# Two modulated layers with windowed attention, Hyena convolution and feed-forward

A Trainium2 kernel in Tile, and a series of changes to it. Each change is traced through the code, then its result is given.

The kernel keeps 640 tokens, 128 of context and 512 latent, as columns of `x`, and works in two column chunks `CSL[0]` (0:320) and `CSL[1]` (320:640). Matmul operands are split into a high and a low part, such as `xh` and `xl`, and three products per block accumulate in PSUM before the scalar and vector engines take the result out. In `attention`, `values` fills slots 0, 1, 2, 3 and 5 of `vh` and `vl`, `values_load` fills slot 4 from the cache, and `weigh` multiplies the turned probabilities with the slots that `CHUNK` names. In `hyena`, `spread` puts the projected columns into sequence order through `grid`, the convolutions run, and `collect` puts the result back into token columns. Waits between engines follow from the reads and writes in the order in which the code issues them, while `tick()` and `settle()` decide where the steps of a pending layer norm stand in that order.

## The inputs

The reference program's inputs, by name, type and shape:

~~~text
x_prompt: float32 [1, 128, 1024]
x_sample: float32 [1, 512, 1024]
cache_k: float32 [1, 1, 128, 16, 64]
cache_v: float32 [1, 1, 128, 16, 64]
c: float32 [1, 1024]
c_ctx: float32 [1024]
mod_w: float32 [2, 1024, 9216]
mod_b: float32 [2, 9216]
ln_g: float32 [2, 3, 1024]
ln_b: float32 [2, 3, 1024]
ffn_w_in: float32 [2, 2, 1024, 5632]
ffn_w_out: float32 [2, 2, 2816, 1024]
attn_w_qkv: float32 [1, 1024, 3072]
attn_w_o: float32 [1, 1024, 1024]
attn_rpb: float32 [1, 16, 15, 31]
hy_w_in: float32 [1, 1024, 3072]
hy_conv_w: float32 [1, 3, 3072]
hy_conv_b: float32 [1, 3072]
hy_f_w1: float32 [1, 33, 64]
hy_f_b1: float32 [1, 64]
hy_f_freq1: float32 [1, 64]
hy_f_w2: float32 [1, 64, 64]
hy_f_b2: float32 [1, 64]
hy_f_freq2: float32 [1, 64]
hy_f_w3: float32 [1, 64, 4096]
hy_f_b3: float32 [1, 4096]
hy_bias: float32 [1, 2, 1024]
hy_w_out: float32 [1, 1024, 1024]
~~~

## The kernel

This version passes the check below. Parts that the changes do not touch are left out, as marked.

~~~python
import math
from contextlib import ExitStack
import numpy as np
import concourse.bass as bass
import concourse.tile as tile
from concourse import mybir
from concourse.bass_isa import ReduceOp
from concourse.masks import make_identity
from concourse._compat import with_exitstack
F32 = mybir.dt.float32
F32R = mybir.dt.float32r
AF = mybir.ActivationFunctionType
ALU = mybir.AluOpType
AX = mybir.AxisListType
PSUM = bass.MemoryType.PSUM
P = 128
D = 1024
KD = D // P
CTX = 128
LAT = 512
T = CTX + LAT
CH = T // 2
FF = 2816
NF = FF // P
GROUPS = ((0, 6), (6, 12), (12, 17), (17, 22))
HEADS = 16
HD = 64
GRID_W = 64
ROWS = LAT // GRID_W
ALPHA = math.sqrt(2.0)
EPS = 1e-5
NEG = -1e30
KEY0 = (0, 64, 192, 320)
NKEY = (192, 256, 256, 192)
UW = T + 4
C0 = 1
L0 = 131
NRAW = 4
NUNIT = 10
NHID = 6
SKEW = 7
NPLAIN = (2, 3, 3, 3)
TICK_OUT = (1, 3, 4, 5)
TICK_IN = (1, 3, 4, 6)
TICK_MIX = (2, 6, 8, 10)
XLOAD = 3
SFILL = (2, 5, 4, 4, 4, 4, 3, 0, 0)
NSUM_FFN = 7
NSUM_MIX = 6
NFILL_A = 6
NFILL_B = 2
FILL = (1, 1, 1, 1, 1, 1)
NSUM = 2
NL = (12, 12, 12, 9)
LOUT = (1, 1)
LLAST = 0
OPOOL = 3
NBIAS = 6
NAHEAD = 2
NQK = 2
NS = 4
NP = 2
NMOD = 8
BAHEAD = 3
SAHEAD = 1
WORK = ((1, 1), (1, 1), (1, 1), (1, 1), (1, 1), (1, 1), (1, 1), (1, 1))
NFILL_C = 1
NFILL_D = 4
HFILL0 = 2
HFILL = ((0, 1), (1, 0), (1, 1), (2, 0), (2, 1), (3, 0))
XPOOL = ((), ())
XDVE = (tuple(range(8)), (2, 5))
MPOOL = (2, 5, 7)
LAG = 2
T1, T2, T4 = (0, 1), (2, 3), (4, 5)
GTYPE_P = (0, 1, 1, 0)
GTYPE_M = (1, 0, 0, 1)
# ... lines 78 to 82 left out
):
    nc = tc.nc
    te, act, dve, pool, sp = nc.tensor, nc.scalar, nc.vector, nc.gpsimd, nc.sync
    def pin(ins):
        return tc.keep_in_program_order(ins)
    class InOrder:
        def __init__(self, engine):
            self.engine = engine
        def __getattr__(self, name):
            call = getattr(self.engine, name)
            return lambda *args, **kw: pin(call(*args, **kw))
    const = ctx.enter_context(tc.tile_pool(name="const", bufs=1))
    res = ctx.enter_context(tc.tile_pool(name="res", bufs=1))
    wp = ctx.enter_context(tc.tile_pool(name="wp", bufs=1))
    tp = ctx.enter_context(tc.tile_pool(name="tp", bufs=6))
    sm = ctx.enter_context(tc.tile_pool(name="sm", bufs=2))
    pmm = ctx.enter_context(tc.tile_pool(name="pmm", bufs=2, space=PSUM))
    pmd = ctx.enter_context(tc.tile_pool(name="pmd", bufs=1, space=PSUM))
    dr = ctx.enter_context(tc.tile_pool(name="dr", bufs=1, space=bass.MemoryType.DRAM))
    def tmp(name, cols=T, parts=P, dt=F32):
        t = tp.tile([P, UW], F32, tag="t", name=name)
        return t[:parts, :cols]
    def mm_bank(name):
        return pmm.tile([P, 512], F32, tag="mm", name=name)
    def md_bank(name):
        return pmd.tile([P, 512], F32, tag="md", name=name)
    ident = const.tile([P, P], F32, name="ident")
    make_identity(nc, ident)
    mean_w = const.tile([P, P], F32, name="mean_w")
    dve.memset(mean_w, 1.0 / D)
    qmask = const.tile([P, 4], F32, name="qmask")
# ... lines 114 to 116 left out
    fold = const.tile([P, 32], F32, name="fold")
    dve.tensor_reduce(fold, ident.rearrange("p (q o) -> p o q", q=4), axis=AX.X, op=ALU.add)
    def load_const(name, shape):
        t = const.tile(list(shape), F32, name=name)
        act.dma_start(out=t, in_=a[name])
        return t
    cond = const.tile([P, KD, 2], F32, name="cond")
    act.dma_start(out=cond, in_=a["cond"])
    conds = const.tile([P, KD, 32], F32, name="conds")
    dve.memset(conds, 0.0)
    act.activation(conds[:, :, 0:2], cond, AF.Silu)
    raws = [wp.tile([P, 1024], F32, name=f"raw{i}") for i in range(NRAW)]
    ring = [[wp.tile([P, 1024], F32R, name=f"w{h}{i}") for h in ("h", "l")] for i in range(3)]
# ... lines 130 to 132 left out
    def raw_next():
        t = raws[at["raw"] % len(raws)]
        at["raw"] += 1
        return t
    def split(pair, src, eng=None):
        act.copy(pair[0], src)
        (eng or dve).tensor_tensor(pair[1], src, pair[0], ALU.subtract)
    def raw_load(src, n=1024):
        raw = raw_next()[:, :n]
        sp.dma_start(out=raw, in_=src)
        return raw
    def wload(src):
        raw = raw_load(src)
        pair = ring[at["w"] % 3]
        at["w"] += 1
        split(pair, raw)
        return pair
# ... lines 150 to 157 left out
    def prefetch(*keys):
        for key in keys:
            fetched[key] = raw_load(a[key[0]][key[1:]])
    def ahead(keys):
        for key in keys:
            early[key] = wload(a[key[0]][key[1:]])
    def halves(pair):
        return [[t[:, 512 * i:512 * i + 512] for t in pair] for i in range(2)]
    def unit():
        u = units[at["u"] % len(units)]
        at["u"] += 1
        return u
    def uload(src, n=1024, eng=None):
        raw = raw_load(src, n)
        out = []
# ... lines 173 to 177 left out
    def uget(key):
        if key in early_u:
            return early_u.pop(key)
        return halves(early.pop(key)) if key in early else uload(a[key[0]][key[1:]])
    def ahead_u(keys):
        for key in keys:
            early_u[key] = uload(a[key[0]][key[1:]])
    mods = [const.tile([P, 72, 2], F32, name=f"mods{l}") for l in range(2)]
    drv = const.tile([P, 6, 3, KD, 2], F32, name="drv")
# ... lines 187 to 201 left out
    def mod_finish(l, blk, sb):
# ... lines 203 to 205 left out
        red = sm.tile([P, 2, 2], F32, tag="modred", name=f"mrd{l}_{blk}")
# ... lines 207 to 210 left out
    def mod_products(raw, acc, t, g0):
        for z in range(2):
            junk = mm_bank("junk")[:, :256]
            for g in range(2):
                dve.scalar_tensor_tensor(junk, raw[:, 256 * g:256 * g + 256], 1.0, condw[0][:, z], ALU.mult, ALU.mult,
                                         accum_out=acc[:, g0 + g, t, z:z + 1])
    def mod_fold(l, blk, acc):
        ps = md_bank(f"mps{l}_{blk}")[:, 0:4]
        for g in range(4):
            te.matmul(ps[32 * g:32 * g + 32], fold, acc[:, g].rearrange("p t z -> p (t z)"), start=True, stop=True)
        ms = mods[l][:, 2 * blk:2 * blk + 2, :]
        dve.tensor_tensor(ms, ps.rearrange("p (t z) -> p t z", t=2),
                          modb[:, l, 2 * blk:2 * blk + 2].unsqueeze(2).broadcast_to([P, 2, 2]), ALU.add)
    def mod_lanes(n, half):
# ... lines 225 to 227 left out
        for _ in range(n):
# ... lines 229 to 239 left out
            acc = sm.tile([P, 4, 2, 2], F32, tag="modacc", name=f"macc{l}_{blk}")
# ... lines 241 to 254 left out
    def mod_vec(l, v):
        return mods[l][:, v * KD:(v + 1) * KD, :]
# ... lines 257 to 269 left out
    def mod_gate(l, j):
        st = 3 * l + j
        f = (0.5 if j != 1 else 1.0) / ALPHA
        dve.tensor_scalar(drv[:, st, 2], mod_vec(l, 3 * j + 2), f, None, ALU.mult)
    x = res.tile([P, KD, T], F32, name="x")
    xh = res.tile([P, KD, T], F32R, name="xh")
    xl = res.tile([P, KD, T], F32R, name="xl")
# ... lines 277 to 279 left out
    def fill_after():
        while fill and fill[0][0] == "then":
            fill.pop(0)[1]()
# ... lines 283 to 290 left out
    def run_fill(n=1):
        for _ in range(2 * n):
            fill_step()
    CSL = (slice(0, CH), slice(CH, T))
    SEG = (((slice(0, CTX), 1), (slice(CTX, CH), 0)), ((slice(CH, T), 0),))
    def gemm(ps, wh, wl, rows, cols, kh, kl):
        n = len(rows)
        for i, k in enumerate(rows):
            te.matmul(ps, wh[:, i, cols], kh(k), start=(i == 0), stop=False)
            te.matmul(ps, wh[:, i, cols], kl(k), start=False, stop=False)
            te.matmul(ps, wl[:, i, cols], kh(k), start=False, stop=(i == n - 1))
            if n == KD and i % 4 == 3:
                tick()
    s1t = [res.tile([P, CH], F32, name=f"s1_{c}") for c in range(2)]
    def residual(ps, dt, c, st, nsum=0):
# ... lines 306 to 309 left out
        if 0 < dt < nsum:
            prev = x[:, 0, CSL[c]] if dt == 1 else s1t[c]
            pool.tensor_tensor(s1t[c], x[:, dt, CSL[c]], prev, ALU.add)
    def mod_apply(dst, dt, c, st):
        for sl, z in SEG[c]:
            o = slice(sl.start - CSL[c].start, sl.stop - CSL[c].start)
            act.activation(dst[:, o], x[:, dt, sl], AF.Identity, bias=drv[:, st, 1, dt, z:z + 1],
                           scale=drv[:, st, 0, dt, z:z + 1])
    kept_xm = {}
    def pair_tmp(name):
        t = tmp(name, 2 * CH)
        return t[:, 0:CH], t[:, CH:2 * CH]
    def modulate(dt, c, st):
        modulate_out(dt, c, modulate_in(dt, c, st))
# ... lines 324 to 332 left out
    def modulate_out(dt, c, xm):
        if dt in XDVE[c]:
            dve.tensor_copy(xh[:, dt, CSL[c]], xm)
        else:
            act.copy(xh[:, dt, CSL[c]], xm)
        eng = pool if dt in XPOOL[c] else dve
        eng.tensor_tensor(xl[:, dt, CSL[c]], xm, xh[:, dt, CSL[c]], ALU.subtract)
    def sqrt_ready(src):
        warm = sm.tile([P, 1], F32, tag="warm", name="warm")
        act.activation(warm, src[:, 0:1], AF.Sqrt, bias=eps_t, scale=0.0)
    QC = CH // 4
    def norm_steps(c, st, bank, nsum):
# ... lines 345 to 369 left out
        rq = sm.tile([P, QC], F32, tag="rq", name=f"rq{st}_{c}", bufs=1)
# ... lines 371 to 393 left out
    class LayerNorm:
        def __init__(self, c, st, bank, nsum, ticks):
            self.gen, self.ticks, self.n = norm_steps(c, st, bank, nsum), list(ticks), 0
        def tick(self):
            self.n += 1
            while self.ticks and self.n >= self.ticks[0]:
                self.ticks.pop(0)
                next(self.gen, None)
        def finish(self):
            for _ in self.gen:
                pass
            self.ticks = []
    pending = []
    def tick():
        for ln in pending:
            ln.tick()
    def settle():
        while pending:
            pending.pop(0).finish()
    def rescale(st, part=range(2 * KD)):
        for i in part:
            dt, sl = i % KD, CSL[i // KD]
            pool.tensor_scalar(x[:, dt, sl], x[:, dt, sl], lng[:, st, dt:dt + 1], lnb[:, st, dt:dt + 1],
                               ALU.mult, ALU.add)
    def xkh(c):
        return lambda k: xh[:, k, CSL[c]]
    def xkl(c):
        return lambda k: xl[:, k, CSL[c]]
    def ffn_scope(n):
        es = ExitStack()
        hp = es.enter_context(tc.tile_pool(name=f"hid{n}", bufs=1))
        pf = es.enter_context(tc.tile_pool(name=f"pf{n}", bufs=5, space=PSUM))
        units.extend(u for pair in ring for u in halves(pair))
        units.extend([hp.tile([P, 512], F32R, name=f"x{h}{i}_{n}") for h in ("h", "l")] for i in range(NUNIT - 6))
        cw = hp.tile([P, 2, 256], F32, name=f"condw{n}")
# ... lines 429 to 433 left out
        tt.extend(hp.tile([P, 4, CH], F32R, name=f"t{i}_{n}") for i in range(6))
        at["u"] = 6
        def close():
            units.clear()
            tt.clear()
            condw.clear()
            at["w"] = 0
        es.callback(close)
        def fbank(name):
            return pf.tile([P, 512], F32, tag="f", name=name)[:, :CH]
        return es, hp, fbank
    FIRST = ((0, 0), (0, 1), (1, 0))
    def ffn_keys(l, j):
        idx = 2 * l + (0 if j == 0 else 1)
        return [("win", idx, f, z) for f, z in FIRST]
    def block(us, i):
        return [t[:, (i % 4) * P:(i % 4 + 1) * P] for t in us[i // 4]]
# ... lines 451 to 475 left out
    def combine_rest(thirds):
        for k, t3 in enumerate(thirds):
            split((xh[:, k, CSL[1]], xl[:, k, CSL[1]]), t3)
    def ffn(l, j, hp, fbank, following):
        idx = 2 * l + (0 if j == 0 else 1)
        st = 3 * l + j
        def xb(dts, c):
            return [(xh[:, k, CSL[c]], xl[:, k, CSL[c]]) for k in dts]
        def tb(t):
            return [(tt[t[0]][:, k], tt[t[1]][:, k]) for k in range(4)]
        plain, lanes = {}, mod_lanes(NL[idx], lambda name: hp.tile([P, 512], F32, tag="s", name=name, bufs=NSUM))
        for g0, g1 in GROUPS:
            nf = g1 - g0
            hh = [hp.tile([P, T], F32R, tag="hh", name=f"hh{idx}_{f}", bufs=NHID) for f in range(g0, g1)]
            hl = [hp.tile([P, T], F32R, tag="hl", name=f"hl{idx}_{f}", bufs=NHID) for f in range(g0, g1)]
            def hidden(f, c, sg, up, eng):
                eng.tensor_tensor(sg, sg, up, ALU.mult)
                split([t[f - g0][:, CSL[c]] for t in (hh, hl)], sg)
# ... lines 494 to 504 left out
            def do_fast(f):
# ... lines 506 to 508 left out
                s1, s2, s3, s4 = [hp.tile([P, 512], F32, tag="s", name=f"s{idx}_{f}_{i}", bufs=NSUM) for i in range(4)]
# ... lines 510 to 597 left out
    def project_load(name, i):
        return [u for h in range(2) for u in halves(wget((name, i, h)))]
    def project(ws, pairs, st, name, bank, nsum=0, nfill=0):
        def one(dt, c):
            b = bank(f"{name}_{dt}_{c}")[:, :CH]
            for k in range(2):
                product(b, ws, 8 * (dt // 4) + 4 * k + dt % 4, [pairs[k][c]], first=(k == 0), last=(k == 1))
            residual(b, dt, c, st, nsum)
# ... lines 606 to 622 left out
    def kept(i):
        return [(xh[:, 2 * i + c, CSL[1]], xl[:, 2 * i + c, CSL[1]]) for c in range(2)]
    def attention():
        st = 1
        with tc.tile_pool(name="at", bufs=1) as ap_, tc.tile_pool(name="psc", bufs=2, space=PSUM) as psc, \
                tc.tile_pool(name="ptp", bufs=2, space=PSUM) as ptp, \
                tc.tile_pool(name="ppv", bufs=1, space=PSUM) as ppv:
            vh = [ap_.tile([P, 6, 256], F32R, name=f"vh{i}") for i in range(2)]
            vl = [ap_.tile([P, 6, 256], F32R, name=f"vl{i}") for i in range(2)]
            biases = [ap_.tile([P, P + 256], F32, name=f"bias{i}") for i in range(NBIAS)]
            for b in biases:
                pool.memset(b[:, 0:P], 0.0)
            def sc_bank(name):
                return psc.tile([P, 512], F32, tag="sc", name=name)
            def tp_bank(name):
                return ptp.tile([P, 512], F32, tag="tp", name=name)
            HR = [slice(HD * e, HD * e + HD) for e in range(2)]
            keys = []
            for n, i in [("wv", 0), ("wqk", 0), ("wqk", 1), ("wv", 1), ("wqk", 2), ("wqk", 3), ("wo", 0), ("wqk", 4),
                         ("wv", 2), ("wqk", 5), ("wo", 1), ("wqk", 6), ("wv", 3), ("wqk", 7), ("wo", 2)]:
                keys += [(n, i, h) for h in range(2)]
            def fetch(key):
                assert keys[0] == key, (keys[0], key)
                pair = wget(keys.pop(0))
                for k in keys[:NAHEAD]:
                    if k not in fetched and k not in early:
                        prefetch(k)
                return pair
            def values_load(g):
                wv = [[t.rearrange("p (k n) -> p k n", k=4) for t in fetch(("wv", g, h))] for h in range(2)]
                cvr = tmp(f"cvr{g}", 256)
                sp.dma_start(out=cvr, in_=a["cv"][:, g * 256:(g + 1) * 256])
                act.copy(vh[g % 2][:, 4], cvr)
                dve.tensor_tensor(vl[g % 2][:, 4], cvr, vh[g % 2][:, 4], ALU.subtract)
                return wv
            def values(g, wv, slot):
                vhg, vlg = vh[g % 2][:, slot], vl[g % 2][:, slot]
                b = mm_bank(f"v{g}_{slot}")
                if slot == 3:
                    spans = [(slice(CTX, CTX + HD), slice(0, 256)), (slice(T - HD, T), slice(256, 512))]
                else:
                    s0 = 0 if slot == 5 else CTX + HD + P * slot
                    spans = [(slice(s0, s0 + P), slice(0, 256))]
                for toks, cols in spans:
                    o = b[0:toks.stop - toks.start, cols]
                    for k in range(KD):
                        whk, wlk = [w[:, k % 4, :] for w in wv[k // 4]]
                        te.matmul(o, xh[:, k, toks], whk, start=(k == 0), stop=False)
                        te.matmul(o, xh[:, k, toks], wlk, start=False, stop=False)
                        te.matmul(o, xl[:, k, toks], whk, start=False, stop=(k == KD - 1))
                        if k % 4 == 3:
                            tick()
                if slot == 3:
                    for i in range(2):
                        split((vhg[HR[i]], vlg[HR[i]]), b[0:HD, 256 * i:256 * i + 256])
                    return
                b = b[:, :256]
                if slot == 5:
                    vc = tmp(f"vc{g}", 256)
                    act.copy(vc, b)
                    sp.dma_start(out=a["nv"][:, g * 256:(g + 1) * 256], in_=vc)
                split((vhg, vlg), b)
            qk = {}
            def qk_slab(pr, z):
                wh, wl = [t.rearrange("p (k n) -> p k n", n=P) for t in fetch(("wqk", pr, z))]
                qk[(pr, z)] = [ap_.tile([P, T], F32R, tag=f"qk{z}{e}", name=f"qk{z}{e}{pr}", bufs=NQK) for e in "hl"]
                return wh, wl
            def qk_gemm(pr, z, c, w):
                th, tl = qk[(pr, z)]
                s = 0.125 if z == 0 else 1.0
                b = mm_bank(f"qk{pr}_{z}_{c}")[:, :CH]
                gemm(b, w[0], w[1], range(KD), slice(0, P), xkh(c), xkl(c))
                act.activation(th[:, CSL[c]], b, AF.Copy, scale=s)
                dve.scalar_tensor_tensor(tl[:, CSL[c]], b, s, th[:, CSL[c]], ALU.mult, ALU.subtract)
                if z == 1 and c == 0:
                    rc = tmp(f"rc{pr}", P)
                    act.copy(rc, b[:, 0:CTX])
                    sp.dma_start(out=a["nk"][pr], in_=rc)
            def keys_queries(pr):
                for z in range(2):
                    w = qk_slab(pr, z)
                    for c in range(2):
                        qk_gemm(pr, z, c, w)
                        yield
            def group_values(g):
                wv = values_load(g)
                for slot in (5, 0, 3, 1, 2):
                    values(g, wv, slot)
                    yield
            cached = {}
            def cache_keys(pr):
                ckr = tmp(f"ckr{pr}", P)
                sp.dma_start(out=ckr, in_=a["ckT"][pr])
                pair = [ap_.tile([P, P], F32R, tag=f"ck{e}", name=f"ck{e}{pr}", bufs=2) for e in "hl"]
                split(pair, ckr)
                cached[pr] = pair
            nb = [0]
            held = {}
            def bias_load(pr, t):
                for e in range(2):
                    b = biases[nb[0] % NBIAS]
                    nb[0] += 1
                    sp.dma_start(out=b[:, P:P + NKEY[t]], in_=a["rpbx"][2 * pr + e, :, t, 0:NKEY[t]])
                    held[(pr, t, e)] = b
            state = {}
            def scores(pr, t):
# ... lines 729 to 745 left out
                S = [ap_.tile([P, P + 256], F32, tag="S", name=f"S{nm}_{e}", bufs=NS)[:, :w] for e in range(2)]
                mx, ng, su = [sm.tile([P, 2], F32, tag=f"sm{i}", name=f"sm{i}_{nm}", bufs=4) for i in range(3)]
# ... lines 748 to 758 left out
            CHUNK = (((0, 4, 0), (192, 0, 0), (128, 3, 1)), ((0, 4, 0), (128, 0, 0), (256, 1, 0)),
                     ((0, 4, 0), (128, 1, 0), (256, 2, 0)), ((0, 4, 0), (128, 2, 0), (192, 3, 2)), ((0, 5, 0),))
            ROWS_OF = (slice(0, P), slice(0, HD), slice(HD, P))
            def turn(pr, t):
                S, w = state.pop((pr, t))
                nm = f"{pr}_{t}"
                p = [ap_.tile([P, 3, 2, P], F32R, tag=f"p{f}", name=f"p{f}{nm}", bufs=NP) for f in "hl"]
# ... lines 766 to 775 left out
            def destination(pr):
                if pr >= 6:
                    return kept(pr - 6)
                oh = ap_.tile([P, T], F32R, tag="oh", name=f"oh{pr}", bufs=2)
                ol_ = ap_.tile([P, T], F32R, tag="ol", name=f"ol{pr}", bufs=2)
                return [(oh[:, CSL[c]], ol_[:, CSL[c]]) for c in range(2)]
            def weigh(pr, t):
                p = state.pop((pr, t))
                g, pi = pr // 2, pr % 2
                vhg, vlg = vh[g % 2], vl[g % 2]
                if t == 4:
                    dst = tp_bank(f"pvc{pr}")[:, 0:2 * P]
                else:
                    if t % 2 == 0:
                        outs[pr] = ppv.tile([P, 512], F32, tag="pv", name=f"pv{pr}_{t}")
                    dst = outs[pr][:, t % 2 * 2 * P:(t % 2 + 1) * 2 * P]
                n = len(CHUNK[t])
                for i, (_, slot, rows) in enumerate(CHUNK[t]):
                    r = ROWS_OF[rows]
                    for f in range(3):
                        v = (vhg, vhg, vlg)[f][r, slot, P * pi:P * pi + P]
                        te.matmul(dst, v, p[f % 2][r, i].rearrange("p e q -> p (e q)"),
                                  start=(i == 0 and f == 0), stop=(i == n - 1 and f == 2))
                if t in (1, 3, 4):
                    collect(pr, t, dst if t == 4 else outs.pop(pr))
            def collect(pr, t, bank):
                if pr not in dsts:
# ... lines 803 to 807 left out
                for e in range(2):
                    r = HR[e]
                    if t == 4:
                        pieces = [(0, slice(0, CTX), bank[r, e * P:(e + 1) * P])]
                    else:
                        src = bank[r].rearrange("p (t e q) -> p t e q", t=2, e=2)[:, :, e]
                        if t == 3:
                            pieces = [(1, slice(CH - 256, CH), src)]
                        else:
                            pieces = [(0, slice(CTX, 256), src[:, 0]), (0, slice(256, CH), src[:, 1, 0:HD]),
                                      (1, slice(0, HD), src[:, 1, HD:P])]
                    for c, cols, s_ in pieces:
                        pair = [x_[r, cols] for x_ in d[c]]
                        if len(s_.shape) == 3:
                            pair = [x_.rearrange("p (t q) -> p t q", t=2) for x_ in pair]
                        split(pair, s_)
            def wo_part(g):
                ws = [u for h in range(2) for u in halves(fetch(("wo", g, h)))]
                pairs = opairs[2 * g:2 * g + 2]
                for dt in range(KD):
                    for c in range(2):
                        b = mm_bank(f"wo{g}_{dt}_{c}")[:, :CH]
                        for k in range(2):
                            product(b, ws, 8 * (dt // 4) + 4 * k + dt % 4, [pairs[k][c]], first=(k == 0), last=(k == 1))
                        residual(b, dt, c, st)
                    if dt % 2:
                        yield
            def mods():
                for _ in range(NMOD):
                    fill_step()
                    yield
            zeros = biases[0]
            def drain(it, n=100):
                for _ in range(n):
                    if next(it, it) is it:
                        return
            wv = values_load(0)
            values(0, wv, 5)
            values(0, wv, 0)
            w0 = qk_slab(0, 0)
            qk_gemm(0, 0, 0, w0)
            settle()
            for slot in (3, 1, 2):
                values(0, wv, slot)
            qk_gemm(0, 0, 1, w0)
            w1 = qk_slab(0, 1)
# ... lines 854 to 870 left out
            NU = len(units_)
# ... lines 872 to 878 left out
            def bias_ahead(i):
                if i < NU and units_[i][1] < 4:
                    bias_load(*units_[i])
# ... lines 882 to 892 left out
                def some(n):
                    while n > 0 and current:
                        if next(current[0], current) is current:
                            current.pop(0)
                        else:
                            n -= 1
# ... lines 899 to 916 left out
    kspec = dr.tile([2, 4, 5, P, 512], F32, name="kspec")
    def filters(consts):
        xw = x.rearrange("p k t -> p (k t)")
        raws.extend(xw[:, 1024 * i:1024 * i + 1024] for i in range(5))
        TWO_PI = 2.0 * math.pi
# ... lines 922 to 924 left out
        MAGIC = 12582912.0
        PI_LO = 3.1415925
        with tc.tile_pool(name="fl", bufs=1) as fl, tc.tile_pool(name="fps", bufs=3, space=PSUM) as fps, \
                tc.tile_pool(name="sps", bufs=2, space=PSUM) as sps:
            zT = tmp("zT", T, 33)
            sp.dma_start(out=zT, in_=a["zT"])
            fv = fl.tile([P, 4 + HD], F32, name="fv")
            sp.dma_start(out=fv, in_=a["fvec"])
            w1 = fl.tile([33, HD], F32, name="w1")
            sp.dma_start(out=w1, in_=a["f_w1"])
            tneg = fl.tile([P, 5], F32, name="tneg")
# ... lines 936 to 941 left out
            hidh = fl.tile([97, T], F32R, name="hidh")
            hidl = fl.tile([97, T], F32R, name="hidl")
            ehx = fl.tile([P, 6, 2, 256], F32R, name="ehx")
            elx = fl.tile([P, 6, 2, 256], F32R, name="elx")
            wE = [fl.tile([97, 256], F32, name=f"wE{i}") for i in range(2)]
# ... lines 947 to 952 left out
            def sbank(name):
                return sps.tile([P, 512], F32, tag="sp", name=name)
            def v2(t):
                return t.rearrange("p (z c) -> p z c", z=2)
            def prepare_load(it):
                pr, o = its[it]
                if o == 0:
                    dl = fl.tile([P, 256], F32, tag="dl", name=f"dl{pr}")
                    sp.dma_start(out=dl, in_=a["delta"][:, pr * 256:(pr + 1) * 256].broadcast_to([P, 256]))
                    dls[pr] = dl
                w3 = fl.tile([65, 2, 256], F32, tag="w3", name=f"w3_{pr}_{o}", bufs=2)
                sp.dma_start(out=w3, in_=a["w3"][o, pr])
                w3s[it] = w3
            def prepare(it):
# ... lines 967 to 969 left out
                if o == 0:
                    dec = fl.tile([P, 5, 256], F32, tag="dec", name=f"dec{pr}", bufs=2)
# ... lines 972 to 976 left out
                wo_ = fl.tile([65, 256], F32, tag="wo", name=f"wo_{pr}_{o}")
# ... lines 978 to 983 left out
                for nm, w, kk_ in (("e", we, 97), ("o", wo_, 65)):
                    wh = fl.tile([kk_, 256], F32R, tag=f"fw{nm}h", name=f"fw{nm}h{pr}_{o}", bufs=2)
                    wl = fl.tile([kk_, 256], F32R, tag=f"fw{nm}l", name=f"fw{nm}l{pr}_{o}", bufs=2)
                    split((wh, wl), w)
                    wsp[it].append((wh, wl, kk_))
            def taps(it, t5):
                pr, o = its[it]
                ps = v2(fps.tile([P, 512], F32, tag="fp", name=f"ft{pr}_{o}_{t5}"))
# ... lines 992 to 1006 left out
                eh[(it, t5)], el[(it, t5)] = h_, l_
            def spectra(it, ps, bn, ts, cols):
                n = len(ts)
                for z, bb in enumerate(bn):
# ... lines 1011 to 1017 left out
            def spectrum(it):
# ... lines 1019 to 1025 left out
                for kt in range(2):
# ... lines 1027 to 1034 left out
                    ks = fl.tile([P, 2, 512], F32, tag="ks", name=f"ks{pr}_{o}_{kt}", bufs=2)
# ... lines 1036 to 1043 left out
            for nm, shp in (("fcc", [P, 1, 128]), ("fsc", [P, 1, 128]), ("fc", [P, 4, 256]), ("fs", [P, 4, 256])):
                for h in ("h", "l"):
                    t = fl.tile(shp, F32R, name=nm + h)
# ... lines 1047 to 1053 left out
            kk = tmp("kk", CH)
            def sine(dst, u, ps, b, f):
                dve.tensor_scalar(u, ps, b, f, ALU.add, ALU.mult)
                dve.tensor_scalar(kk, u, 1.0 / TWO_PI, MAGIC, ALU.mult, ALU.add)
# ... lines 1058 to 1064 left out
            ps = fps.tile([P, 512], F32, tag="fp", name="fmlp1")[:, :CH]
# ... lines 1066 to 1068 left out
            ps = fps.tile([P, 512], F32, tag="fp", name="fmlp2")[:, :CH]
# ... lines 1070 to 1097 left out
    def hyena():
        st = 4
        with tc.tile_pool(name="hy", bufs=1) as hy, tc.tile_pool(name="ptr", bufs=1, space=PSUM) as ptr, \
                tc.tile_pool(name="pfw", bufs=2, space=PSUM) as pfw, \
                tc.tile_pool(name="piv", bufs=2, space=PSUM) as piv:
            G = {}
            for ty in range(2):
                for par in range(2):
                    for h in ("h", "l"):
                        t = hy.tile([P, 3 + par, P], F32R, name=f"g{ty}{par}{h}")
# ... lines 1108 to 1110 left out
            for ty in range(2):
                t = hy.tile([HD, P], F32, name=f"bc{ty}")
                sp.dma_start(out=t, in_=a[f"bc{ty}"])
                t2 = hy.tile([P, HD], F32, name=f"ib{ty}")
                sp.dma_start(out=t2, in_=a[f"ib{ty}"])
                bc.append((t, t2))
            U = [hy.tile([P, UW], F32, name="U0")]
            Y = [hy.tile([P, UW], F32, name="Y0")]
# ... lines 1119 to 1122 left out
            V = slice(1, 643)
            def fw(t):
                return t[:, L0:L0 + 256].rearrange("p (i q) -> p q i", q=2)
            def bw(t):
                return t[:, L0 + 511:L0 + 255:-1].rearrange("p (i q) -> p q i", q=2)
            def grid(t):
                return t[:, L0:L0 + LAT].rearrange("p (r m j) -> p m r j", m=8, j=8)
            def hy_bank(name):
                return piv.tile([P, 512], F32, tag="iv", name=name)
            parts, done = {}, [0]
            def input_stream():
                todo = [(pr, part, h) for pr in range(4) for part in range(3) for h in range(2)]
                def weights(item):
                    pr, part, h = item
                    return [t.rearrange("p (k n) -> p k n", n=P) for t in wget(("hyin", 2 * pr + h, part))]
                def chunk(item, c, w, bank):
                    pr, part, h = item
                    b = bank(f"hy{part * 8 + 2 * pr + h}_{c}")[:, :CH]
                    gemm(b, w[0], w[1], range(KD), slice(0, P), xkh(c), xkl(c))
                    return b
                def spread(c, b):
                    u = U[0]
                    if c == 0:
                        act.copy(u[:, C0:C0 + CTX], b[:, 0:CTX])
                    lsl = b[:, CTX:CH] if c == 0 else b
                    act.copy(grid(u)[:, 0:3] if c == 0 else grid(u)[:, 3:8],
                             lsl.rearrange("p (m r j) -> p m r j", r=8, j=8))
                def conv3(item):
                    pr, part, h = item
                    fi = part * 8 + 2 * pr + h
                    u = U[0]
                    o = hy.tile([P, UW], F32, tag="u", name=f"u{fi}", bufs=10)
                    act.activation(o[:, V], u[:, V], AF.Identity, bias=convb[:, fi:fi + 1],
                                   scale=convw[:, 1, fi:fi + 1])
                    for tap, sl in ((0, slice(0, 642)), (2, slice(2, 644))):
                        dve.scalar_tensor_tensor(o[:, V], u[:, sl], convw[:, tap, fi:fi + 1], o[:, V],
                                                 ALU.mult, ALU.add)
                    parts[item] = o
                    done[0] += 1
                head = [(item, weights(item)) for item in todo[:3]]
                first = [chunk(item, 0, w, mm_bank if i < 2 else hy_bank) for i, (item, w) in enumerate(head)]
                settle()
                for i, item in enumerate(todo):
                    if i < 3:
                        w = head[i][1]
                        spread(0, first[i])
                    else:
                        w = weights(item)
                        spread(0, chunk(item, 0, w, mm_bank))
                    yield
                    spread(1, chunk(item, 1, w, mm_bank))
                    conv3(item)
                    yield
            stream = input_stream()
            def step(n=1):
                for _ in range(n):
                    next(stream, None)
            def need(n):
                while done[0] < n:
                    next(stream)
            class Conv:
                pass
            def begin(pr, o):
# ... lines 1186 to 1190 left out
                pa = ptr.tile([P, 512], F32, tag="tr", name=f"pa{nm}").rearrange("p (q c) -> p q c", q=2)
# ... lines 1192 to 1207 left out
                for i, pp in enumerate((pa, pb)):
                    pair = [hy.tile([P, 2, 256], F32R, tag=f"a{i}{e}", name=f"a{i}{e}{nm}") for e in ("h", "l")]
# ... lines 1210 to 1212 left out
            def ctx_rows(v):
                nm = v.nm
                pcx = ptr.tile([P, 512], F32, tag="tr", name=f"pc{nm}")[:HD].rearrange("p (i c) -> p i c", i=2)
# ... lines 1216 to 1218 left out
                v.ac = hy.tile([HD, 2, 256], F32, tag="ac", name=f"ac{nm}")
                act.copy(v.ac, pcx)
            def forward(v, s):
                nm = v.nm
                ksb = hy.tile([P, 2, 256], F32, tag="ksb", name=f"ksb{nm}_{s}", bufs=2)
                sp.dma_start(out=ksb, in_=kspec[v.o, v.pr, s].rearrange("p (z c) -> p z c", z=2))
                ps = pfw.tile([P, 512], F32, tag="fw", name=f"fw{nm}_{s}").rearrange("p (z c) -> p z c", z=2)
# ... lines 1226 to 1250 left out
                yh, yl = [hy.tile([P, 2, 256], F32R, tag=f"y{e}", name=f"y{e}{nm}_{s}", bufs=2) for e in "hl"]
# ... lines 1252 to 1254 left out
            def inverse(v, s):
                nm = v.nm
                if s == 4:
                    v.ivc = ptr.tile([P, 512], F32, tag="tr", name=f"ivc{nm}")[:, :256].rearrange(
# ... lines 1259 to 1263 left out
                if s == 0:
                    v.iv = [piv.tile([P, 512], F32, tag="iv", name=f"iv{nm}_{h}").rearrange("p (e n) -> p e n", e=2)
# ... lines 1266 to 1268 left out
                for h in range(2):
                    hs = slice(h * P, (h + 1) * P)
                    for e, ty in ((0, GTYPE_P[s]), (1, GTYPE_M[s])):
# ... lines 1272 to 1274 left out
                        o = v.iv[h][:, e]
                        te.matmul(o, yh[:, e, hs], gh, start=first, stop=False, skip_group_check=True)
                        te.matmul(o, yh[:, e, hs], gl, start=False, stop=False, skip_group_check=True)
                        te.matmul(o, yl[:, e, hs], gh, start=False, stop=(s == 3), skip_group_check=True)
            def finish(v):
                need(6 * v.pr + 4 + 2 * v.o)
# ... lines 1281 to 1283 left out
                for h in range(2):
                    ct = 2 * v.pr + h
                    y = Y[0]
                    dsb = tmp(f"d{v.nm}_{h}", 320)
                    act.copy(dsb[:, 0:256], v.iv[h][:, 1])
                    act.copy(dsb[:, 256:320], v.ivc[:, h, 1])
                    dq = dsb[:, 0:256].rearrange("p (q i) -> p q i", q=2)
                    eq = v.iv[h][:, 0].rearrange("p (q i) -> p q i", q=2)
                    dve.tensor_tensor(fw(y), eq, dq, ALU.add)
                    dve.tensor_tensor(bw(y), eq, dq, ALU.subtract)
                    dve.tensor_tensor(y[:, C0:C0 + 64], v.ivc[:, h, 0], dsb[:, 256:320], ALU.add)
                    dve.tensor_tensor(y[:, C0 + 127:C0 + 63:-1], v.ivc[:, h, 0], dsb[:, 256:320], ALU.subtract)
                    zn = v.z[h]
                    dve.scalar_tensor_tensor(zn[:, V], zn[:, V], hbias[:, v.o, ct:ct + 1], y[:, V], ALU.mult, ALU.add)
                    pool.tensor_tensor(zn[:, V], zn[:, V], parts[(v.pr, 1 + v.o, h)][:, V], ALU.mult)
            def collect(v):
                zp = []
                pr = v.pr
                for h in range(2):
                    if pr == 3:
                        dst = kept(h)
                    else:
                        zh, zl = [hy.tile([P, T], F32R, tag=f"z{e}", name=f"z{e}{pr}_{h}", bufs=2) for e in "hl"]
                        dst = [(zh[:, CSL[c]], zl[:, CSL[c]]) for c in range(2)]
                    z = v.z[h]
                    for c in range(2):
                        lsrc = grid(z)[:, 0:3] if c == 0 else grid(z)[:, 3:8]
                        ldst = [t[:, CTX:CH] if c == 0 else t for t in dst[c]]
                        split([t.rearrange("p (m r j) -> p m r j", r=8, j=8) for t in ldst], lsrc)
                        if c == 0:
                            split([t[:, 0:CTX] for t in dst[c]], z[:, C0:C0 + CTX])
                    zp.append(dst)
                return zp
            def middle(v):
                v.ys = {}
                def fwd(s):
                    forward(v, s)
                    if s < 4:
                        v.ys[s] = v.y
# ... lines 1323 to 1359 left out
    eps_t = const.tile([P, 1], F32, name="eps_t")
    dve.memset(eps_t, EPS / (ALPHA * ALPHA))
    def queue(l, v0, v1, after):
        for blk in range(4 * v0, 4 * v1):
            fill.append(("block", l, blk))
        fill.append(("then", after))
    modb = load_const("modb", (P, 2, 72))
    def consts():
        return (load_const("lng", (P, 6, KD)), load_const("lnb", (P, 6, KD)),
                load_const("convw", (P, 3, 24)), load_const("convb", (P, 24)), load_const("hbias", (P, 2, KD)))
# ... lines 1370 to 1419 left out
def _constants():
# ... lines 1421 to 1424 left out
    for ty, s in ((0, 1.0), (1, -1.0)):
        g = np.cos(th) + s * np.sin(th)
        for par in range(2):
# ... lines 1428 to 1432 left out
            c[f"g{ty}{par}h"], c[f"g{ty}{par}l"] = hi, lo
    d = np.concatenate([np.arange(0, L, 2), np.arange(1, L, 2)])
    ang = np.pi * d[:, None] * (order[None] + 0.5) / L
    sg = np.where(order % 2 == 0, 1.0, -1.0)
    for nm, m in (("fc", np.cos(ang)), ("fs", np.sin(ang) * sg)):
        hi, lo = _split(m.reshape(4, P, 256).transpose(1, 0, 2))
        c[nm + "h"], c[nm + "l"] = hi, lo
    k = np.arange(CTX)
    sg = np.where(k % 2 == 0, 1.0, -1.0)
    ang = np.pi * k[:, None] * (k[None] + 0.5) / CTX
    for nm, m in (("fcc", np.cos(ang)), ("fsc", np.sin(ang) * sg)):
        hi, lo = _split(m[:, None, :])
        c[nm + "h"], c[nm + "l"] = hi, lo
    n = np.arange(CTX // 2)
    ang = np.pi * (n[:, None] + 0.5) * (k[None] + 0.5) / CTX
    for ty, s in ((0, 1.0), (1, -1.0)):
        m = (np.cos(ang) + s * sg * np.sin(ang)).astype(np.float32)
# ... lines 1450 to 1452 left out
    zs, tn = [], []
    for Ls, dd in ((CTX, np.arange(CTX)), (LAT, d)):
        pos = dd.astype(f32)[:, None]
        t = pos / f32(Ls - 1)
        bands = np.linspace(1e-4, 15, 16, dtype=f32)
        a_ = (f32(2.0 * math.pi) * pos / f32(Ls)) * bands
        a64 = a_.astype(np.float64)
        zs.append(np.concatenate([t, np.cos(a64), -np.sin(a64)], 1))
        tn.append(-t[:, 0])
    c["zT"] = np.concatenate(zs, 0).T.astype(f32)
    c["tneg"] = np.concatenate(tn).reshape(5, P).T.astype(f32)
    c["delta"] = np.abs(np.linspace(math.log(1e-2) / 1.5, math.log(1e-2) / 0.3, D, dtype=f32))[None]
    return c
def _token_order():
    return np.arange(LAT).reshape(8, 8, 8).transpose(1, 0, 2).reshape(-1)
def _rpb_layout(rpb):
    h = rpb.shape[0]
    padded = np.concatenate([rpb, np.full((h, rpb.shape[1], 1), NEG, np.float32)], 2)
    qt, kt = np.arange(P), np.arange(256)
    out = []
    for t in range(4):
        q, k = P * t + qt, np.minimum(KEY0[t] + kt, LAT - 1)
        qr, qc = (q // 8) % 8, q // 64 * 8 + q % 8
        kr, kc = (k // 8) % 8, k // 64 * 8 + k % 8
        c0 = np.clip(qc - 8, 0, GRID_W - 16)
        ok = (kc[None] >= c0[:, None]) & (kc[None] < c0[:, None] + 16)
        col = np.where(ok, kc[None] - qc[:, None] + 15, 31)
        out.append(padded[:, kr[None] - qr[:, None] + 7, col])
    return np.stack(out, 2)
def _layout(i):
    c = {}
    def fm(v):
        return np.asarray(v).reshape(-1, P).T
    xt = np.concatenate([i["x_prompt"][0], i["x_sample"][0][_token_order()]], 0).T
    c["xT"] = xt.reshape(KD, P, T).transpose(1, 0, 2)
    c["cond"] = np.stack([fm(i["c"][0]), fm(i["c_ctx"])], 2)
    c["modw"] = i["mod_w"].reshape(2, 2, 4, P, 36, 256).transpose(0, 4, 1, 3, 2, 5)
    w = i["mod_w"].reshape(2, 4, 256, 72, 4, 32)
    c["modt"] = w.transpose(0, 3, 1, 5, 4, 2).reshape(2, 72, P, D)
    c["condw"] = np.stack([i["c"].reshape(-1), i["c_ctx"].reshape(-1)], 0).reshape(2, 4, 256).transpose(1, 0, 2).reshape(4, 512)
    c["modb"] = i["mod_b"].reshape(2, 72, P).transpose(2, 0, 1)
    c["lng"] = i["ln_g"].reshape(6, KD, P).transpose(2, 0, 1)
    c["lnb"] = i["ln_b"].reshape(6, KD, P).transpose(2, 0, 1)
    c["convw"] = i["hy_conv_w"][0].reshape(3, 24, P).transpose(2, 0, 1)
    c["convb"] = fm(i["hy_conv_b"][0])
    c["hbias"] = i["hy_bias"][0].reshape(2, KD, P).transpose(2, 0, 1)
    c["win"] = i["ffn_w_in"].reshape(4, KD, P, 2, NF, P).transpose(0, 4, 3, 2, 1, 5).reshape(4, NF, 2, P, D)
    wo = i["ffn_w_out"].reshape(4, NF, P, KD, P).transpose(0, 2, 3, 1, 4)
    c["wout"] = np.concatenate([wo[:, :, :, g0:g1].reshape(4, P, -1) for g0, g1 in GROUPS], 2)
    qkv = i["attn_w_qkv"][0].reshape(KD, P, 3, D)
    c["wqk"] = qkv[:, :, 0:2].reshape(KD, P, 2, 8, P).transpose(3, 2, 1, 0, 4).reshape(8, 2, P, D)
    c["wv"] = qkv[:, :, 2].reshape(2, 4, P, 4, 256).transpose(3, 0, 2, 1, 4).reshape(4, 2, P, D)
    def proj(w):
        return w.reshape(4, 2, P, 2, 512).transpose(0, 3, 2, 1, 4).reshape(4, 2, P, D)
# ... lines 1507 to 1519 left out
_OUTS = {"y": (P, KD, T), "nk": (8, P, P), "nv": (P, D)}
def kernel(**inputs):
# ... lines 1522 to 1527 left out
    for name, arr in arrays.items():
        feed["in_" + name] = arr
        args[name] = nc.dram_tensor("in_" + name, arr.shape, mybir.dt.from_np(arr.dtype), kind="ExternalInput").ap()
    for name, shape in _OUTS.items():
        args[name] = nc.dram_tensor("out_" + name, shape, F32, kind="ExternalOutput").ap()
# ... lines 1533 to 1543 left out
~~~

## The check

Each version is built for the chip and then run in the instruction-level simulator with its race detector on. The run must end, and the outputs must be finite and agree with the reference within bounds. A version can fail by a data race (a PSUM bank conflict among them), a semaphore race, a deadlock, NaN or inf, wrong values, a read of memory that it has not written, or a refusal by the build. The simulator fills memory that was never written with NaN and refuses most reads of bytes that still belong to an earlier tile. Tile gives a tile its slot at its first write; tiles of one tag take their slots in the order in which the code first writes them, while other ready work may be reordered; a deadlock over slots is found when the kernel is built.

## Change 1, to the kernel above

This one passes the check and is taken as given; a later change starts from it.

~~~diff
--- before.py
+++ after.py
@@ -683,6 +683,8 @@
                     sp.dma_start(out=a["nv"][:, g * 256:(g + 1) * 256], in_=vc)
                 split((vhg, vlg), b)
             qk = {}
+            PLACE = (((slice(0, 192), slice(0, 192)), (slice(192, 256), slice(T - HD, T)),
+                      (slice(256, CH), slice(192, 256))), ((slice(0, CH), slice(256, T - HD)),))
             def qk_slab(pr, z):
                 wh, wl = [t.rearrange("p (k n) -> p k n", n=P) for t in fetch(("wqk", pr, z))]
                 qk[(pr, z)] = [ap_.tile([P, T], F32R, tag=f"qk{z}{e}", name=f"qk{z}{e}{pr}", bufs=NQK) for e in "hl"]
~~~

## Change 2, on top of change 1

~~~diff
--- before.py
+++ after.py
@@ -658,25 +658,16 @@
             def values(g, wv, slot):
                 vhg, vlg = vh[g % 2][:, slot], vl[g % 2][:, slot]
                 b = mm_bank(f"v{g}_{slot}")
-                if slot == 3:
-                    spans = [(slice(CTX, CTX + HD), slice(0, 256)), (slice(T - HD, T), slice(256, 512))]
-                else:
-                    s0 = 0 if slot == 5 else CTX + HD + P * slot
-                    spans = [(slice(s0, s0 + P), slice(0, 256))]
-                for toks, cols in spans:
-                    o = b[0:toks.stop - toks.start, cols]
-                    for k in range(KD):
-                        whk, wlk = [w[:, k % 4, :] for w in wv[k // 4]]
-                        te.matmul(o, xh[:, k, toks], whk, start=(k == 0), stop=False)
-                        te.matmul(o, xh[:, k, toks], wlk, start=False, stop=False)
-                        te.matmul(o, xl[:, k, toks], whk, start=False, stop=(k == KD - 1))
-                        if k % 4 == 3:
-                            tick()
-                if slot == 3:
-                    for i in range(2):
-                        split((vhg[HR[i]], vlg[HR[i]]), b[0:HD, 256 * i:256 * i + 256])
-                    return
+                s0 = {5: 0, 3: CTX}.get(slot, 2 * CTX + P * slot)
+                toks = slice(s0, s0 + P)
                 b = b[:, :256]
+                for k in range(KD):
+                    whk, wlk = [w[:, k % 4, :] for w in wv[k // 4]]
+                    te.matmul(b, xh[:, k, toks], whk, start=(k == 0), stop=False)
+                    te.matmul(b, xh[:, k, toks], wlk, start=False, stop=False)
+                    te.matmul(b, xl[:, k, toks], whk, start=False, stop=(k == KD - 1))
+                    if k % 4 == 3:
+                        tick()
                 if slot == 5:
                     vc = tmp(f"vc{g}", 256)
                     act.copy(vc, b)
@@ -694,8 +685,9 @@
                 s = 0.125 if z == 0 else 1.0
                 b = mm_bank(f"qk{pr}_{z}_{c}")[:, :CH]
                 gemm(b, w[0], w[1], range(KD), slice(0, P), xkh(c), xkl(c))
-                act.activation(th[:, CSL[c]], b, AF.Copy, scale=s)
-                dve.scalar_tensor_tensor(tl[:, CSL[c]], b, s, th[:, CSL[c]], ALU.mult, ALU.subtract)
+                for src, dst in PLACE[c]:
+                    act.activation(th[:, dst], b[:, src], AF.Copy, scale=s)
+                    dve.scalar_tensor_tensor(tl[:, dst], b[:, src], s, th[:, dst], ALU.mult, ALU.subtract)
                 if z == 1 and c == 0:
                     rc = tmp(f"rc{pr}", P)
                     act.copy(rc, b[:, 0:CTX])
@@ -814,14 +806,13 @@
                     else:
                         src = bank[r].rearrange("p (t e q) -> p t e q", t=2, e=2)[:, :, e]
                         if t == 3:
-                            pieces = [(1, slice(CH - 256, CH), src)]
+                            pieces = [(1, slice(P, 2 * P), src[:, 0]), (1, slice(2 * P, CH), src[:, 1, 0:HD]),
+                                      (0, slice(CTX + HD, 2 * CTX), src[:, 1, HD:P])]
                         else:
-                            pieces = [(0, slice(CTX, 256), src[:, 0]), (0, slice(256, CH), src[:, 1, 0:HD]),
-                                      (1, slice(0, HD), src[:, 1, HD:P])]
+                            pieces = [(0, slice(CTX, CTX + HD), src[:, 0, 0:HD]), (0, slice(2 * CTX, CH), src[:, 0, HD:P]),
+                                      (1, slice(0, P), src[:, 1])]
                     for c, cols, s_ in pieces:
                         pair = [x_[r, cols] for x_ in d[c]]
-                        if len(s_.shape) == 3:
-                            pair = [x_.rearrange("p (t q) -> p t q", t=2) for x_ in pair]
                         split(pair, s_)
             def wo_part(g):
                 ws = [u for h in range(2) for u in halves(fetch(("wo", g, h)))]
@@ -845,11 +836,11 @@
                         return
             wv = values_load(0)
             values(0, wv, 5)
-            values(0, wv, 0)
+            values(0, wv, 3)
             w0 = qk_slab(0, 0)
             qk_gemm(0, 0, 0, w0)
             settle()
-            for slot in (3, 1, 2):
+            for slot in (0, 1, 2):
                 values(0, wv, slot)
             qk_gemm(0, 0, 1, w0)
             w1 = qk_slab(0, 1)
@@ -1131,6 +1122,8 @@
                 return t[:, L0:L0 + LAT].rearrange("p (r m j) -> p m r j", m=8, j=8)
             def hy_bank(name):
                 return piv.tile([P, 512], F32, tag="iv", name=name)
+            COLUMNS = (((slice(CTX, 2 * CTX), slice(0, 8, 7)), (slice(2 * CTX, CH), slice(1, 2))),
+                       ((slice(0, CH), slice(2, 7)),))
             parts, done = {}, [0]
             def input_stream():
                 todo = [(pr, part, h) for pr in range(4) for part in range(3) for h in range(2)]
@@ -1146,9 +1139,8 @@
                     u = U[0]
                     if c == 0:
                         act.copy(u[:, C0:C0 + CTX], b[:, 0:CTX])
-                    lsl = b[:, CTX:CH] if c == 0 else b
-                    act.copy(grid(u)[:, 0:3] if c == 0 else grid(u)[:, 3:8],
-                             lsl.rearrange("p (m r j) -> p m r j", r=8, j=8))
+                    for cols, m in COLUMNS[c]:
+                        act.copy(grid(u)[:, m], b[:, cols].rearrange("p (m r j) -> p m r j", r=8, j=8))
                 def conv3(item):
                     pr, part, h = item
                     fi = part * 8 + 2 * pr + h
@@ -1309,9 +1301,9 @@
                         dst = [(zh[:, CSL[c]], zl[:, CSL[c]]) for c in range(2)]
                     z = v.z[h]
                     for c in range(2):
-                        lsrc = grid(z)[:, 0:3] if c == 0 else grid(z)[:, 3:8]
-                        ldst = [t[:, CTX:CH] if c == 0 else t for t in dst[c]]
-                        split([t.rearrange("p (m r j) -> p m r j", r=8, j=8) for t in ldst], lsrc)
+                        for cols, m in COLUMNS[c]:
+                            split([t[:, cols].rearrange("p (m r j) -> p m r j", r=8, j=8) for t in dst[c]],
+                                  grid(z)[:, m])
                         if c == 0:
                             split([t[:, 0:CTX] for t in dst[c]], z[:, C0:C0 + CTX])
                     zp.append(dst)
@@ -1466,7 +1458,8 @@
     c["delta"] = np.abs(np.linspace(math.log(1e-2) / 1.5, math.log(1e-2) / 0.3, D, dtype=f32))[None]
     return c
 def _token_order():
-    return np.arange(LAT).reshape(8, 8, 8).transpose(1, 0, 2).reshape(-1)
+    o = np.arange(LAT).reshape(8, 8, 8).transpose(1, 0, 2).reshape(-1)
+    return np.concatenate([o[:HD], o[LAT - HD:], o[HD:LAT - HD]])
 def _rpb_layout(rpb):
     h = rpb.shape[0]
     padded = np.concatenate([rpb, np.full((h, rpb.shape[1], 1), NEG, np.float32)], 2)
~~~

The change moves the last 64 latent tokens behind the first 64 in `_token_order` and rewrites the column slices in `values`, `qk_gemm`, attention's `collect` and `hyena` for that order. Two things are to be checked: whether `PLACE`, `COLUMNS` and the pieces in `collect` all describe the permutation in `_token_order`, and whether every `xh` and `xl` column read before `settle()` is already written for this stage.

`_token_order` now lists the 64-token blocks as 0, 7, 1, 2 to 6, so `x` holds block 0 in columns 128:192, block 7 in 192:256, block 1 in 256:320 and 2 to 6 in 320:640. `COLUMNS` pairs 128:256 with `slice(0, 8, 7)`, rows 0 and 7, then rows 1 and 2 to 6. `PLACE` sends 192:256 to 576:640, 256:320 to 192:256 and chunk 1 to 256:576, which leaves `th` and `tl` in block order 0 to 7, as `_rpb_layout` counts. `collect` inverts that: tiles 0 and 1 give 128:192, 256:320 and chunk 1's 0:128; tiles 2 and 3 give chunk 1's 128:320 and chunk 0's 192:256. One permutation throughout.

Slot 3 reads 128:256, blocks 0 and 7, the row halves of `CHUNK`; slots 0 to 2 start at 256, 384 and 512.

Ahead of `settle()`, slot 5 reads 0:128, slot 3 reads 128:256 and `qk_gemm(0, 0, 0, w0)` reads 0:320. The version it starts from already read 0:320 there, with slot 0's 192:320 at the place where slot 3 now stands; `modulate_out` writes all of `CSL[0]` for one `dt` with one copy and one subtraction, so 128:192 is ready whenever 192:256 is. Slot 0, whose 256:384 enters `CSL[1]`, runs after `settle()`.

Verdict: it passes the check.

Result: the version passed the check.

## Change 3, on top of change 2

~~~diff
--- before.py
+++ after.py
@@ -836,7 +836,7 @@
                         return
             wv = values_load(0)
             values(0, wv, 5)
-            values(0, wv, 3)
+            values(0, wv, 0)
             w0 = qk_slab(0, 0)
             qk_gemm(0, 0, 0, w0)
             settle()
~~~

The change makes the second `values` call of group 0, ahead of `settle()`, compute slot 0 in place of slot 3, and leaves the later loop over `(0, 1, 2)` as it was. Two things are to be checked: whether the `xh` and `xl` columns under slot 0's `toks` are final before `settle()`, and whether each slot of `vh[0]` and `vl[0]` named in `CHUNK` is written before `weigh` reads it.

Slot 0 has `s0` = 2 * 128 = 256, so its `toks` are 256:384: columns 256:320 lie in `CSL[0]` and 320:384 in `CSL[1]`. Ahead of `settle()` the `values` and `qk_gemm` calls of the version it starts from read only 0:320 of `xh` and `xl`, so 64 columns of chunk 1 are now read early. The loop over `(0, 1, 2)` computes slot 0 again after `settle()` and overwrites all 128 rows and 256 columns before any `weigh`. The early product is never consumed.

`values_load(0)` writes slot 4, and the calls for group 0 write 5, 0, then 0, 1 and 2. Slot 3 of `vh[0]` and `vl[0]` gets no write for group 0, and `("wv", 0)` stands only once per half in `keys`, so `group_values` cannot supply it for this group; group 2 fetches behind `("wo", 0)`.

`CHUNK[0]` ends with `(128, 3, 1)` and `CHUNK[3]` with `(192, 3, 2)`. For pair 0 at `t` = 0, the `f` = 0 matmul of `weigh` reads `vh[0][0:64, 3, 0:128]`. Those bytes still belong to an earlier tile, and the read is refused; on a chip stale data would be summed.

Verdict: it reads memory that it has not written, or goes out of bounds.

Result: the version read memory that it had not written, or went out of bounds.

~~~text
RuntimeError: Attempt to read data for sbuf tensor vh0_6658 (id: 522) accessed memory that's potentially conflicting with
  - xl0_0_1742 (line 427, id: 232)
~~~

## Change 4, on top of change 2

~~~diff
--- before.py
+++ after.py
@@ -1139,8 +1139,9 @@
                     u = U[0]
                     if c == 0:
                         act.copy(u[:, C0:C0 + CTX], b[:, 0:CTX])
-                    for cols, m in COLUMNS[c]:
-                        act.copy(grid(u)[:, m], b[:, cols].rearrange("p (m r j) -> p m r j", r=8, j=8))
+                    lsl = b[:, CTX:CH] if c == 0 else b
+                    act.copy(grid(u)[:, 0:3] if c == 0 else grid(u)[:, 3:8],
+                             lsl.rearrange("p (m r j) -> p m r j", r=8, j=8))
                 def conv3(item):
                     pr, part, h = item
                     fi = part * 8 + 2 * pr + h
~~~

The change makes `spread` copy each half's latent columns into consecutive `grid(u)` rows, `0:3` and `3:8`, instead of looping over `COLUMNS`. Two things are to be checked: whether the `grid(u)` row that receives each column of `b` is the one `_token_order` assigns to that column's token, and whether hyena's `collect`, which reads `grid(z)` through `COLUMNS`, returns each token to the column it came from.

`_token_order` places the 64-token blocks as 0, 7, 1, 2 to 6. Chunk 0's latent columns 128:320 therefore hold blocks 0, 7 and 1, and chunk 1 holds blocks 2 to 6. `grid(u)` views `u` in sequence order, so its row m must receive block m. The new copies fill rows `0:3` with blocks 0, 7, 1 and rows `3:8` with blocks 2 to 6. Only block 0 lands right; block 7 sits in row 1, block 1 in row 2, and so on up to block 6 in row 7. Sizes agree, 3 * 64 = 192 and 5 * 64 = 320, so nothing is unwritten or refused. `conv3` and the long convolutions then mix neighbours in a false order.

`collect` reads through `COLUMNS`: rows 0 and 7 go to columns 128:256, row 1 to 256:320, rows 2 to 6 to chunk 1. Row 7, carrying block 6, returns to block 7's columns, and row 1, carrying block 7, to block 1's. So 448 of 512 latent tokens come back in other tokens' columns. Context columns keep their own copies, so the latent output alone is wrong.

Verdict: it gives wrong values.

Result: the version gave wrong values.

~~~text
output 0 (1, 128, 1024): relative error 5.363e-06 (under 2e-2 is asked for); farthest at (0, 114, 478): -4.567705154418945 for -4.567732334136963
output 1 (1, 512, 1024): relative error 1.311e-01 (under 2e-2 is asked for); farthest at (0, 101, 927): -1.3343935012817383 for 0.578944742679596
output 2 (1, 1, 128, 16, 64): relative error 2.302e-06 (under 2e-2 is asked for); farthest at (0, 0, 53, 10, 24): -3.908339738845825 for -3.9083642959594727
output 3 (1, 1, 128, 16, 64): relative error 2.280e-06 (under 2e-2 is asked for); farthest at (0, 0, 4, 15, 36): -3.4300506114959717 for -3.4300742149353027
~~~
